# A change to a kernel

A Trainium2 kernel in raw Bass. Each change is traced through the code before it is run; then its result is given, and at the end why.

## The inputs

From the reference program:

~~~python
D_MODEL = 1024
BATCH = 1
SEQ = 256
DEPTH = 1
HEAD_DIM = 64
BRANCH_WIDTH = D_MODEL // 2
N_BRANCHES = 4
N_HEADS = BRANCH_WIDTH // HEAD_DIM
SSM_HEADS = N_HEADS
SSM_GROUPS = 2
SSM_STATE = 128
SSM_CONV = 4
SSM_CHUNK = 256
SSM_BC = SSM_GROUPS * SSM_STATE
SSM_CONV_DIM = BRANCH_WIDTH + 2 * SSM_BC
MOBA_BLOCK = 256
MOBA_TOPK = 3
MOBA_Q_CHUNK = 64
FOX_Q_BLOCK = 128
SWA_WINDOW = 128
SWA_KV_HEADS = 2
REL_BUCKETS = 32
REL_MAX_EXACT = REL_BUCKETS // 2
REL_MAX_DISTANCE = 1024
N_BIAS_HEADS = 2 * N_HEADS
D_FF = 256 * math.ceil(8 * D_MODEL / 3 / 256)
NORM_EPS = 1e-6
SPLIT_SIZES = (
    BRANCH_WIDTH,
    SSM_CONV_DIM,
    SSM_HEADS,
    3 * BRANCH_WIDTH,
    3 * BRANCH_WIDTH,
    N_HEADS,
    BRANCH_WIDTH,
    2 * SWA_KV_HEADS * HEAD_DIM,
    N_BRANCHES * D_MODEL,
)
D_IN_PROJ = sum(SPLIT_SIZES)
SPLIT_POINTS = [int(v) for v in np.cumsum(SPLIT_SIZES)[:-1]]
DEPTH_2 = 2
N_MIXERS = 2
HG_HEADS = 8
HG_DK = D_MODEL // HG_HEADS
HG_CHUNK = 64
def setup_inputs(seed=0):
    out = dict(first_inputs(seed))
    for name, value in second_inputs(seed + 1).items():
        if name != "x":
            out[name + "_2"] = value
    return out
def setup_inputs(seed=0):
    import zlib
    import numpy as np
    out = dict(_drawn_inputs(seed))
    spreads = {}
    factors = {'conv_b': 3.041,
     'sinks': 2.7,
     'norm_mix_2': 2.747,
     'norm_ffn_2': 3.103,
     'norm_final_2': 8.113,
     'hgrn_lb_2': 7.265,
     'hgrn_norm_2': 4.163,
     'lru_conv_b_2': 8.106,
     'lru_ba_2': 64.0,
     'lru_bx_2': 60.647}
    for name, (base, spread) in spreads.items():
        noise = np.random.default_rng([zlib.crc32(name.encode()), seed]).standard_normal(out[name].shape)
        drawn = base * np.exp(spread * noise) if base else spread * noise
        out[name] = jnp.asarray(drawn.astype(out[name].dtype))
    for name, factor in factors.items():
        out[name] = (out[name] * factor).astype(out[name].dtype)
    return out
~~~

## The kernel

This version passes the check below. Parts that the changes do not touch are left out, as marked.

~~~python
import math
from contextlib import ExitStack
import numpy as np
import concourse.bass as bass
from concourse import mybir
f32 = mybir.dt.float32
f32r = mybir.dt.float32r
i32 = mybir.dt.int32
ACT = mybir.ActivationFunctionType
ALU = mybir.AluOpType
D = 1024
FF = 2816
# ... lines 13 to 42 left out
    def wait_ge(self, sem, value):
        if self.passed.get(sem.name, 0) < value:
            self.passed[sem.name] = value
            self.engine.wait_ge(sem, value)
# ... lines 47 to 54 left out
def build(nc, a):
    V, A, G, T, S = nc.vector, nc.scalar, nc.gpsimd, nc.tensor, nc.sync
    vq, aq, gq, tq, sq = Waits(V), Waits(A), Waits(G), Waits(T), Waits(S)
    with ExitStack() as root:
        def sem(name):
            return root.enter_context(nc.semaphore(name))
# ... lines 61 to 72 left out
        vec = sbuf(root, "vec", [128, 128])
# ... lines 74 to 76 left out
        banks = [root.enter_context(nc.psum_tensor(f"bank{i}", [128, 512], f32)) for i in range(8)]
# ... lines 78 to 118 left out
        uc = sbuf(lr, "uc", [128, 8, 256])
        ch = sbuf(lr, "ch", [128, 8, 256], f32r)
        cl = sbuf(lr, "cl", [128, 8, 256], f32r)
        rg = sbuf(lr, "rg", [128, 8, 256])
        ig = sbuf(lr, "ig", [128, 8, 256])
        aT = sbuf(lr, "aT", [128, 8, 256])
        th = sbuf(lr, "th", [128, 8, 256])
# ... lines 126 to 141 left out
        cst = ring[:, 0, 0, 0:40].rearrange("p (i n) -> p i n", n=8)
        l0, l1, lam = vec[:, 104:112], vec[:, 112:120], vec[:, 96:104]
# ... lines 144 to 156 left out
        unit_at = {}
# ... lines 158 to 160 left out
        def cols(key, w, n0, n, kc=8, k0=0):
            unit(key, [(0, n, w[k0 * 128:(k0 + kc) * 128, n0:n0 + n].rearrange("(c p) n -> p c n", p=128))], kc, n)
# ... lines 163 to 196 left out
        for j in range(2):
            cols(("d", j), w_in, 4624 + j * 256, 256)
        unit(("dk",), [(64 * j, 64, w_in[:, 5136 + (j // 2) * 64:5200 + (j // 2) * 64].rearrange("(c p) n -> p c n", p=128))
                       for j in range(4)], 8, 256)
        cols(("dv",), w_in, 5264, 128)
# ... lines 202 to 209 left out
        for j in range(4):
            cols(("hf", j), hw, 1024 + j * 256, 256)
            cols(("hq", j), hw, j * 256, 256)
# ... lines 213 to 217 left out
        ffn_units(1, fi[0], 0, fi[0], FF, fo[0])
        lw = a["lru_w_in_2"][0]
        def lru_gate_unit(h):
            blocks = slice(2 * h, 2 * h + 2)
            unit(("lg", h), [(256 * i, 256, a[name][0, blocks].rearrange("b (c p) n -> p (b c) n", p=128))
                             for i, name in enumerate(("lru_wx_2", "lru_wa_2"))], 4, 512)
        for j in range(4):
            cols(("lu", j), lw, 1024 + 256 * j, 256)
# ... lines 226 to 233 stand in the diff
        NU = len(units)
        raw_value, loads = [], [0] * NS
        for j, (pieces, _, _) in enumerate(units):
            loads[j % NS] += 16 * len(pieces)
            raw_value.append(loads[j % NS])
        starts = [unit_at[k] for k in (("g", 0, 0), ("hf", 0), ("g", 1, 0), ("lu", 0), ("g", 2, 0))] + [NU]
        def on_pool(j, h):
# ... lines 241 to 250 left out
        s_full = [sem(f"bank_full{b}") for b in range(8)]
# ... lines 252 to 259 left out
        s_arg, s_exp, s_vec = sem("exp_argument_set"), sem("exp_set"), sem("vec_done")
# ... lines 261 to 272 left out
        s_pad, s_uch, s_ucl = sem("pad_set"), sem("ch_set"), sem("cl_set")
        s_ax, s_aa, s_ti, s_tr, s_root, s_scan = (sem(n) for n in ("input_gate_set", "decay_set", "gated_input_set", "factor_set", "root_set", "scanned"))
        s_gel, s_gy, s_hs = sem("gelu_set"), sem("gated_set"), sem("lru_out_set")
# ... lines 276 to 278 left out
        def turn(key, b, fills=1):
            fills_of[b] += fills
            turns[key] = (b, evacuations[b], fills_of[b])
            evacuations[b] += 1
            return b
        def free(key):
            b, n, _ = turns[key]
            return s_evac[b], n
        def full(*key):
            b, _, n = turns[key]
            return s_full[b], n
        def evac(*key):
            b, n, _ = turns[key]
            return s_evac[b], n + 1
        def bank_of(*key):
            return banks[turns[key][0]]
        used = {}
# ... lines 296 to 332 left out
        def hi_set(j, h):
            return s_hi[j % NS][h], j // NS + 1
        def lo_set(j, h):
            return s_lo[j % NS][h], j // NS + 1
# ... lines 337 to 358 left out
        def evacuated(*key):
            return s_evac[turns[key][0]]
        def halves_of(by_token):
            return [[(s, i) if by_token else (i, s) for i in range(2)] for s in range(2)]
        def tensor_program():
            rotation, rot_banks, side = [0], [[0, 1, 2]], [0]
            def next_bank():
                rotation[0] += 1
                return rot_banks[0][(rotation[0] - 1) % len(rot_banks[0])]
            def still(out, j, m, xh, xl, ks, hi, lo, i0=0, first=True, last=True):
                wh, wl = whole(whi, j), whole(wlo, j)
# ... lines 370 to 385 left out
            def moving(out, j, t, xh, xl, ks, c0, n, hi, lo, first=True, last=True):
                wh, wl = whole(whi, j), whole(wlo, j)
                r, c = slice(128 * t, 128 * t + 128), slice(c0, c0 + n)
                half_k = units[j][1] // 2
                for i, k in enumerate(ks):
                    tq.wait_ge(*hi_set(j, i // half_k))
                    tq.wait_ge(*hi(k))
                    T.matmul(out, xh[:, k, r], wh[:, i, c], start=first and i == 0, stop=False)
                for i, k in enumerate(ks):
                    tq.wait_ge(*lo_set(j, i // half_k))
                    T.matmul(out, xh[:, k, r], wl[:, i, c], start=False, stop=False)
                for i, k in enumerate(ks):
                    tq.wait_ge(*lo(k))
# ... lines 399 to 402 left out
            def project_columns(key, e, tiles=2):
                j = unit_at[key]
                b = turn(("col", *key), next_bank())
                tq.wait_ge(*free(("col", *key)))
                for m in range(2):
                    t = still(banks[b][:, 256 * m:256 * m + 256], j, m, hh, hl, range(8), *of_norm(e))
                t.then_inc(s_full[b], 1)
                used[j, 0] = used[j, 1] = full("col", *key)
            def project_tokens(key, e, between=None):
                bs = [turn(("tok", *key, 0), next_bank()), turn(("tok", *key, 1), next_bank(), 2)]
                for part in range(2):
                    j = unit_at[(*key, part)]
                    for t in range(2):
                        if part == 0:
                            tq.wait_ge(*free(("tok", *key, t)))
                        tok = moving(banks[bs[t]][:, :], j, t, hh, hl, range(4 * part, 4 * part + 4), 0, 512, *of_norm(e),
                                     first=part == 0, last=part == 1)
                        if t == 1 or part == 1:
                            tok.then_inc(s_full[bs[t]], 1)
                    b, _, n = turns["tok", *key, 1]
                    used[j, 0] = used[j, 1] = (s_full[b], n - 1 + part)
                    if between is not None:
                        between(part)
            def transposes(c, e):
                for n in range(2):
                    b = turn(("tr", e, 2 * c + n), 4 + 2 * n + c)
                    for k in range(2):
                        for t in range(2):
                            col = 512 * c + 256 * n + 128 * k
                            tq.wait_ge(*hn_set(e, 2 * c + t))
                            tq.wait_ge(*free(("tr", e, 2 * c + n)))
                            tok = T.transpose(banks[b][:, 256 * k + 128 * t:256 * k + 128 * t + 128], hn[:, t, col:col + 128], ident[:, :])
                    tok.then_inc(s_full[b], 1)
            def project_pair(keys, e):
                js = [unit_at[key] for key in keys]
                bs = [turn(("col", *key), next_bank(), 2) for key in keys]
                for part in range(2):
                    for i, j in enumerate(js):
                        for m in range(2):
                            if part == 0:
                                tq.wait_ge(*free(("col", *keys[i])))
                            tok = still(banks[bs[i]][:, 256 * m:256 * m + 256], j, m, hh, hl, range(4 * part, 4 * part + 4),
                                        *of_norm(e), i0=4 * part, first=part == m == 0, last=part == m == 1)
                        tok.then_inc(s_full[bs[i]], 1)
                        used[j, part] = (s_full[bs[i]], turns["col", *keys[i]][2] - 1 + part)
                        if part == 1 and i == 0:
                            turn(("fac", e), 4)
                            tq.wait_ge(s_diag, SPREAD[e] + 2)
                            tq.wait_ge(*free(("fac", e)))
                            for t in range(2):
                                tok = T.matmul(banks[4][:, 128 * t:128 * t + 128], diag[:, t, :], ident[:, :], start=True, stop=True)
# ... lines 454 to 460 stand in the diff
                    for t, c in halves[s]:
                        b, name = 4 + 2 * t + c, ("add", e, t, c)
                        if n == 0:
                            turn(name, b, n_units if b == 7 else 1)
                            tq.wait_ge(*free(name))
                        tok = moving(banks[b][:, :], j, t, xh, xl, [2 * n, 2 * n + 1], 512 * c, 512, hi, lo,
                                     first=n == 0, last=n == n_units - 1)
                        if b == 7 or n == n_units - 1:
# ... lines 469 to 484 stand in the diff
                for t, c in halves[1]:
                    turn(("sq", e, t, c), 4 + 2 * t + c, 0)
            for t in range(2):
                for c in range(2):
                    turn(("sq", 0, t, c), 4 + 2 * t + c, 0)
            for t in range(2):
                for c in range(2):
                    b = turn(("tr", 0, 2 * t + c), 4 + 2 * t + c)
                    tq.wait_ge(*hn_set(0, 2 * t + c))
                    tq.wait_ge(s_diag, t + 1)
                    tq.wait_ge(*free(("tr", 0, 2 * t + c)))
# ... lines 496 to 498 left out
                    tok.then_inc(s_full[b], 1)
            project_columns(("xbc", 0), 0)
            turn(("vec",), 6)
            tq.wait_ge(s_small, 256)
            tq.wait_ge(*const("ident"))
            tq.wait_ge(*free(("vec",)))
            T.transpose(banks[6][:, 0:120], vrows, ident[0:120, 0:120]).then_inc(s_full[6], 1)
            turn(("u",), 7)
            tq.wait_ge(*free(("u",)))
            T.matmul(banks[7][0:16, 0:384], rb[:, 0:16], rb[:, 16:400], start=True, stop=True).then_inc(s_full[7], 1)
            for j in range(1, 4):
                project_columns(("xbc", j), 0)
            j = unit_at["dtf",]
            b = turn(("dtf",), next_bank())
            tq.wait_ge(*free(("dtf",)))
            for t in range(2):
                tok = moving(banks[b][:, 16 * t:16 * t + 16], j, t, hh, hl, range(8), 0, 16, *of_norm(0))
            tok.then_inc(s_full[b], 1)
# ... lines 517 to 520 left out
            for tt in range(2):
                b = turn(("xst", tt), 4 + tt)
                tq.wait_ge(*free(("xst", tt)))
# ... lines 524 to 526 left out
                tok.then_inc(s_full[b], 1)
            for g in range(2):
# ... lines 529 to 531 left out
                tq.wait_ge(*free(("cb", g)))
                T.matmul(banks[b][:, 0:256], bt[:, 0:128], ct[:, 0:256], start=True, stop=True)
                T.matmul(banks[b][:, 256:384], bt[:, 128:256], ct[:, 128:256], start=True, stop=True).then_inc(s_full[b], 1)
# ... lines 535 to 537 left out
            tq.wait_ge(*free(("nac",)))
            T.matmul(banks[4][:, 0:8], tri[:, 0, 0:128], aa[:, 0, :], start=True, stop=True)
            T.matmul(banks[4][:, 8:16], tri[:, 0, 128:256], aa[:, 0, :], start=True, stop=False)
            T.matmul(banks[4][:, 8:16], tri[:, 1, 128:256], aa[:, 1, :], start=False, stop=True).then_inc(s_full[4], 1)
            project_tokens(("cv",), 0)
            def mamba_decay(h):
# ... lines 544 to 546 left out
                tq.wait_ge(*free(("dec", h)))
# ... lines 548 to 550 left out
                T.matmul(banks[b][:, 256:384], ident[:, :], negu[:, :], start=False, stop=True).then_inc(s_full[b], 1)
# ... lines 552 to 675 left out
            def level(j, i):
# ... lines 677 to 684 left out
                tq.wait_ge(*free(("lev", j, i)))
# ... lines 686 to 693 left out
                tok.then_inc(s_full[b], 1)
# ... lines 695 to 697 left out
            def outputs(g2):
                for tt in range(2):
# ... lines 700 to 706 left out
                    tq.wait_ge(*free(("oo", g2, tt)))
                    for i in range(4):
                        hd = 4 * g2 + i
                        vs, out = slice(128 * hd, 128 * hd + 128), banks[b][:, 128 * i:128 * i + 128]
# ... lines 711 to 713 left out
                    tok.then_inc(s_full[b], 1)
            def turn_outputs(cs):
                for c in cs:
                    b = turn(("tr", 4, c), c % 2)
                    tq.wait_ge(*free(("tr", 4, c)))
# ... lines 719 to 723 left out
                    tok.then_inc(s_full[b], 1)
# ... lines 725 to 731 left out
                for name in ("hv", "hg"):
                    project_tokens((name, g2), 3, lambda part: levels(name, g2, part))
                if g2 == 0:
                    levels("rest", 0)
                    outputs(0)
            turn_outputs((0, 1))
            levels("rest", 1)
# ... lines 739 to 775 stand in the diff
            def split(j, h):
                if j >= NU or (j, h) in done:
                    return
                done.add((j, h))
                aq.wait_ge(s_raw[j % NS][h], raw_value[j])
                if j >= NS:
                    aq.wait_ge(*used[j - NS, h])
# ... lines 783 to 787 left out
            def use(key, ahead=NS - 1):
                split_to(unit_at[key] + ahead)
            def columns(key, dst, func, scale=1.0):
                use(key)
                b = bank_of("col", *key)
                aq.wait_ge(*full("col", *key))
                A.activation(dst, two(b[:, :]), func, scale=scale).then_inc(evacuated("col", *key), 1)
            def tokens(key, dst, func, scale=(1.0, 1.0)):
                use((*key, 0))
                use((*key, 1))
                for t in range(2):
                    aq.wait_ge(*full("tok", *key, t))
                    A.activation(dst[:, t, :], bank_of("tok", *key, t)[:, :], func, scale=scale[t]).then_inc(evacuated("tok", *key, t), 1)
            def square(e, t, c):
                aq.wait_ge(*free(("sq", e, t, c)))
                A.activation(bank_of("sq", e, t, c)[:, :], x[:, t, 512 * c:512 * c + 512], ACT.Square, scale=1.0 / 32,
                             accum_out=st[:, 2 * t + c:2 * t + c + 1]).then_inc(evacuated("sq", e, t, c), 1)
            def turned(c, e):
                for n in range(2):
                    q = 2 * c + n
                    aq.wait_ge(*full("tr", e, q))
                    A.activation(hh[:, 2 * q:2 * q + 2, :], two(bank_of("tr", e, q)[:, :]), ACT.Copy).then_inc(s_hh, 1)
            def project_pair(keys, e, bc, evacs):
# ... lines 811 to 815 left out
                A.activation(bc[:, :], banks[4][:, 0:256], ACT.Copy).then_inc(evacuated("fac", e), 1)
# ... lines 817 to 820 left out
            def add_product(key, n_units, e, by_token=False, before_last=None, again=None):
                for n in range(n_units):
                    use((*key, n), min(2, n_units - 1 - n))
                if before_last is not None:
                    before_last()
                for s in range(2):
                    if s == 1:
                        j = unit_at[(*key, n_units - 1)]
                        split_to(j + 1)
                        split(j + 2, 0)
                        if e != 8:
                            turned(0, e)
                    for t, c in halves_of(by_token)[s]:
                        square(e, t, c)
                    if again is not None:
                        for t in range(2):
                            y = again[:, t, :]
                            aq.wait_ge(s_y1, 2 * s + t + 1)
                            A.activation(y, y, ACT.Square, scale=1.0 / 32,
                                         accum_out=st[:, 16 + 2 * t + s:17 + 2 * t + s]).then_inc(s_y2, 1)
# ... lines 841 to 851 left out
            def conv_first(dst, src, c, w0, b0, ready, first_set):
                aq.wait_ge(*ready)
                A.activation(dst, src[:, c, 0:256], ACT.Identity, scale=vec[:, w0 + c:w0 + c + 1],
                             bias=vec[:, b0 + c:b0 + c + 1]).then_inc(first_set, 1)
# ... lines 856 to 938 left out
            def attention(n, fills, rest):
                slot = ATT[n][5]
                def exponents(h):
                    s = h % 2
                    lg, pr = ring[:, 0, s, :], ring[:, 1, s, :]
# ... lines 944 to 986 left out
            for c in range(4):
                sl = slice(2 * c, 2 * c + 2)
# ... lines 989 to 1008 left out
            def f_of(j):
                sl = slice(2 * j, 2 * j + 2)
                aq.wait_ge(*evac("col", "hf", j))
                A.activation(kT[:, sl, :], fT[:, sl, :], ACT.Sigmoid, scale=-1.0)
                A.activation(fT[:, sl, :], fT[:, sl, :], ACT.Sigmoid).then_inc(s_fsig, 1)
# ... lines 1014 to 1017 left out
            def levels(*key):
                for j, i in LEVEL.get(key, []):
                    if i == 8:
                        aq.wait_ge(*full("lev", j, 8))
                        A.activation(S01[:, 2 * j:2 * j + 2, :], bank_of("lev", j, 8)[:, 0:256].rearrange("p (h t) -> p h t", h=2),
                                     ACT.Copy).then_inc(evacuated("lev", j, 8), 1)
            def tokens_of(name, g2):
                factors = (factor(3, 0), factor(3, 1))
                sl = slice(512 * g2, 512 * g2 + 512)
# ... lines 1027 to 1029 left out
                for t in range(2):
                    key = ("tok", name, g2, t)
                    aq.wait_ge(*full(*key))
                    if name == "hv":
                        A.activation(vt[:, t, sl], bank_of(*key)[:, :], ACT.Copy, scale=factors[t]).then_inc(evacuated(*key), 1)
                    else:
                        A.activation(sgt[:, t, sl], bank_of(*key)[:, :], ACT.Silu, scale=factors[t]).then_inc(evacuated(*key), 1)
            def outputs(g2):
                for tt in range(2):
                    aq.wait_ge(*full("oo", g2, tt))
                    for i in range(4):
                        t = A.activation(hn[:, tt, 512 * g2 + 128 * i:512 * g2 + 128 * i + 128], bank_of("oo", g2, tt)[:, 128 * i:128 * i + 128],
                                         ACT.Square, accum_out=mstat[:, 8 * tt + 4 * g2 + i:8 * tt + 4 * g2 + i + 1])
                    t.then_inc(s_osq, 1)
            def turn_outputs(cs):
                for c in cs:
                    aq.wait_ge(*full("tr", 4, c))
                    aq.wait_ge(*used[unit_at["hg", 1, 1], 1])
                    A.activation(hh[:, 2 * c:2 * c + 2, :], two(bank_of("tr", 4, c)[:, :]), ACT.Copy).then_inc(s_hh, 1)
# ... lines 1049 to 1063 left out
            levels("rest", 1)
            outputs(1)
            add_product(("ho",), 4, 5, before_last=lambda: turn_outputs((2, 3)))
            feed_forward(1, 5, 6)
            def conv_start(j):
                for c in (2 * j, 2 * j + 1):
                    conv_first(uc[:, c, :], up, c, 40, 72, evac("col", "lu", j), s_conv0)
            def conv_round(j):
# ... lines 1072 to 1125 stand in the diff
            done = set()
            own = own_v
            def split(j, h):
                if j >= NU or (j, h) in done:
                    return
                done.add((j, h))
                if on_pool(j, h):
                    return
                vq.wait_ge(*hi_set(j, h))
# ... lines 1135 to 1139 left out
            def use(key, ahead=NS - 1):
                split_to(unit_at[key] + ahead)
            def by_row(e, t, c, row):
                h = slice(512 * c, 512 * c + 512)
                V.tensor_tensor(hn[:, t, h], x[:, t, h], wrow[:, row % 2, h], ALU.mult).then_inc(s_hn, 1)
            def mean_of(name, e, t, c):
                col = 2 * t
                vq.wait_ge(*evac("sq", e, t, c))
                V.tensor_scalar(name, st[:, col:col + 1], st[:, col + 1:col + 2], EPS, ALU.add, ALU.add).then_inc(s_var, 1)
            def turned(c, e):
                for n in range(2):
                    q = 2 * c + n
                    sl = slice(2 * q, 2 * q + 2)
                    vq.wait_ge(*hh_set(e, 2 * q))
                    V.tensor_tensor(hl[:, sl, :], two(bank_of("tr", e, q)[:, :]), hh[:, sl, :].bitcast(f32),
                                    ALU.subtract).then_inc(evacuated("tr", e, q), 1)
# ... lines 1156 to 1169 left out
            def scaled(dst, key, e, bc):
                vq.wait_ge(*full("col", *key))
                vq.wait_ge(*evac("fac", e))
                V.tensor_tensor(dst, two(bank_of("col", *key)[:, :]), bc[:, :].rearrange("p (o t) -> p o t", o=1).broadcast_to([128, 2, 256]),
                                ALU.mult).then_inc(evacuated("col", *key), 1)
            def add_product(key, n_units, e, ef=None, by_token=False, before_last=None, again=None):
# ... lines 1176 to 1179 left out
                for s in range(2):
# ... lines 1181 to 1187 left out
                    for t, c in halves_of(by_token)[s]:
                        b, xc = bank_of("add", e, t, c), x[:, t, 512 * c:512 * c + 512]
                        vq.wait_ge(*full("add", e, t, c))
                        if ef is None:
                            V.tensor_tensor(xc, xc, b[:, :], ALU.add).then_inc(evacuated("add", e, t, c), 1)
                        else:
                            V.scalar_tensor_tensor(xc, b[:, :], factor(ef, t), xc, ALU.mult, ALU.add).then_inc(evacuated("add", e, t, c), 1)
# ... lines 1195 to 1215 left out
                    elif s == 1:
# ... lines 1217 to 1219 left out
                        for t in range(2):
# ... lines 1221 to 1225 left out
                            V.tensor_scalar(f, f, f1[t], EPS, ALU.mult, ALU.add).then_inc(s_var, 1)
# ... lines 1227 to 1235 left out
            for t in range(2):
                if t == 1:
                    split_to(0)
                for c in range(2):
                    h = (slice(0, 128), slice(4 * c, 4 * c + 4), slice(128 * t, 128 * t + 128))
                    vq.wait_ge(s_hh, 2 * t + c + 1)
                    V.tensor_tensor(hl[h], bank_of("tr", 0, 2 * t + c)[:, :].rearrange("p (k t) -> p k t", k=4), hh[h].bitcast(f32),
                                    ALU.subtract).then_inc(evacuated("tr", 0, 2 * t + c), 1)
            def conv_taps(dst, src, c, w0, n):
# ... lines 1245 to 1248 left out
                V.scalar_tensor_tensor(dst, src[:, c, 3:259], vec[:, w0 + 24 + c:w0 + 25 + c], dst, ALU.mult, ALU.add).then_inc(s_conv, 1)
# ... lines 1250 to 1257 left out
            V.tensor_tensor(y0, bank_of("dtf")[:, 0:32].rearrange("p (t n) -> p t n", n=16), bias16, ALU.add).then_inc(evacuated("dtf"), 1)
# ... lines 1259 to 1262 left out
            def softplus(y, tmp, y_set, n):
# ... lines 1264 to 1267 left out
                vq.wait_ge(*own.mark(V.tensor_scalar(z, e, 2.0, None, ALU.add)))
# ... lines 1269 to 1272 left out
                for k in (15, 13, 11, 9, 7, 5, 3):
                    vq.wait_ge(*own.mark(V.scalar_tensor_tensor(p, p, 1.0 / k, q, ALU.add, ALU.mult)))
                vq.wait_ge(*own.mark(V.scalar_tensor_tensor(p, p, 1.0, z, ALU.add, ALU.mult)))
                vq.wait_ge(*own.mark(V.tensor_scalar(e, y, 0.0, None, ALU.max)))
                return own.mark(V.scalar_tensor_tensor(e, p, 2.0, e, ALU.mult, ALU.add))
            vq.wait_ge(*evac("vec"))
            m = own.mark(V.tensor_tensor(cst[:, 0, :], l0, l1, ALU.max))
            vq.wait_ge(*m)
            V.tensor_tensor(cst[:, 1, :], l0, cst[:, 0, :], ALU.subtract)
            V.tensor_tensor(cst[:, 2, :], l1, cst[:, 0, :], ALU.subtract).then_inc(s_arg, 1)
            vq.wait_ge(s_exp, 1)
            vq.wait_ge(*own.mark(V.tensor_tensor(cst[:, 0, :], cst[:, 1, :], cst[:, 2, :], ALU.add)))
            vq.wait_ge(*own.mark(V.reciprocal(cst[:, 0, :], cst[:, 0, :])))
            V.tensor_tensor(l0, cst[:, 1, :], cst[:, 0, :], ALU.mult)
            vq.wait_ge(*own.mark(V.tensor_tensor(l1, cst[:, 2, :], cst[:, 0, :], ALU.mult)))
# ... lines 1288 to 1295 stand in the diff
            vq.wait_ge(*sp_set)
            V.tensor_tensor(aa, dtf[:, 1, :, 0:8], am[:, 0, 0:1, :].broadcast_to([128, 2, 8]), ALU.mult).then_inc(s_a, 1)
            for j in range(4):
                use(("c", j))
            for tt in range(2):
                vq.wait_ge(*evac("xst", tt))
                V.tensor_tensor(xdt[:, tt, :].rearrange("p (h d) -> p h d", d=64), xst[:, tt, :].rearrange("p (h d) -> p h d", d=64),
                                dtf[:, 1, tt, 0:8].rearrange("p (h o) -> p h o", o=1).broadcast_to([128, 8, 64]), ALU.mult).then_inc(s_xdt, 1)
            vq.wait_ge(*full("nac"))
            V.tensor_scalar(nac, banks[4][:, 0:16].rearrange("p (t n) -> p t n", n=8), -1.0, None, ALU.mult).then_inc(evacuated("nac"), 1)
# ... lines 1306 to 1310 left out
            for h in range(8):
# ... lines 1312 to 1317 left out
                if h >= 2:
                    b, _, last = turns["y", 1]
                    vq.wait_ge(s_full[b], last - 8 + h - 1)
# ... lines 1321 to 1330 left out
            for tt in range(2):
                vq.wait_ge(*own_ym)
                vq.wait_ge(*full("y", 1))
                V.tensor_tensor(ym[:, tt, :], ym[:, tt, :], banks[6 + tt][:, :], ALU.add).then_inc(evacuated("y", tt), 1)
# ... lines 1335 to 1337 left out
            for tt in range(2):
                sc = st[:, 8 + tt:9 + tt]
                vq.wait_ge(s_ysq, tt + 1)
                V.tensor_scalar(sc, sc, 1.0 / 512, EPS, ALU.mult, ALU.add).then_inc(s_var, 1)
# ... lines 1342 to 1345 left out
            def branch(i, j):
                use(("br", i, j))
                for half_ in range(2):
# ... lines 1349 to 1353 left out
                    if i == 0:
                        V.scalar_tensor_tensor(ac, ga, 1.0, bv_, ALU.add, ALU.mult).then_inc(evacuated(*key), 1)
                    else:
                        V.scalar_tensor_tensor(ga, ga, 1.0, bv_, ALU.add, ALU.mult).then_inc(evacuated(*key), 1)
# ... lines 1358 to 1363 left out
            def fill(what):
# ... lines 1365 to 1369 left out
                elif what[0] == "ym":
                    for c in range(2):
                        sl = slice(2 * c, 2 * c + 2)
# ... lines 1373 to 1377 left out
            def attention(n, fills, rest):
                window, slot = ATT[n][4:]
                def logits(h):
                    s, b = h % 2, bank_of("s", n, h)
                    lg, w = ring[:, 0, s, :], window(h)
# ... lines 1383 to 1390 left out
                    for t, (c0, c1, w0) in enumerate(((0, 128, 128), (128, 384, 0))):
                        tok = V.tensor_tensor_reduce(out=lg[:, c0:c1], in0=b[:, c0:c1], in1=w[:, w0:256], op0=ALU.add, op1=ALU.max,
                                                     scale=1.0, scalar=sinks[:, h:h + 1] if n == 3 else -3e38, accum_out=mx[:, t:t + 1])
# ... lines 1394 to 1427 left out
            for c in range(4):
                sl = slice(2 * c, 2 * c + 2)
# ... lines 1430 to 1458 left out
            def f_of(j):
                sl = slice(2 * j, 2 * j + 2)
# ... lines 1461 to 1470 left out
            def level(j, i):
# ... lines 1472 to 1491 left out
                V.copy_predicated(Ss[:, 4 * j:4 * j + 4, :], lev[:, 7 - i:8 - i, :].broadcast_to([128, 4, 128]),
                                  b[:, :].rearrange("p (i t) -> p i t", i=4)).then_inc(evacuated("lev", j, i), 1)
# ... lines 1494 to 1496 left out
            def outputs(g2):
                for tt in range(2):
# ... lines 1499 to 1501 left out
                    V.tensor_scalar(mcol, mcol, 1.0 / 128, EPS, ALU.mult, ALU.add).then_inc(s_var, 1)
# ... lines 1503 to 1507 left out
                    t.then_inc(evacuated("oo", g2, tt), 1)
            def turn_outputs(cs):
                for c in cs:
                    sl = slice(2 * c, 2 * c + 2)
                    vq.wait_ge(*hh_set(4, 2 * c))
                    V.tensor_tensor(hl[:, sl, :], two(bank_of("tr", 4, c)[:, :]), hh[:, sl, :].bitcast(f32),
                                    ALU.subtract).then_inc(evacuated("tr", 4, c), 1)
# ... lines 1515 to 1522 left out
            for t in range(2):
                for h in range(2):
                    cs = slice(512 * h, 512 * h + 512)
# ... lines 1526 to 1537 left out
            add_product(("ho",), 4, 5, before_last=lambda: turn_outputs((2, 3)))
# ... lines 1539 to 1541 left out
                scaled(up[:, 2 * j:2 * j + 2, 3:259], ("lu", j), 6, bc_lr)
            def y_of(j):
                scaled(yg[:, 2 * j:2 * j + 2, :], ("ly", j), 6, bc_lr)
            def conv_unit(j):
                sl = slice(2 * j, 2 * j + 2)
                for c in (2 * j, 2 * j + 1):
                    conv_taps(uc[:, c, :], up, c, 40, 8 + c + 1)
                vq.wait_ge(s_uch, j + 1)
# ... lines 1550 to 1562 stand in the diff
                t.then_inc(s_scan, 1)
            def gated(n):
                sl = slice(2 * n, 2 * n + 2)
                vq.wait_ge(s_gel, n + 1)
                vq.wait_ge(s_scan, n + 1)
                V.tensor_tensor(yg[:, sl, :], yg[:, sl, :], ig[:, sl, :], ALU.mult).then_inc(s_gy, 1)
# ... lines 1569 to 1601 stand in the diff
            add_product(("lo",), 4, 7)
            feed_forward(2, 7, 8)
        def gpsimd_program():
            done = set()
            def split_to(j):
                for i in range(j + 1):
                    split(i)
            def split(j):
                if j >= NU or j in done:
                    return
                done.add(j)
                if on_pool(j, 1):
                    gq.wait_ge(*hi_set(j, 1))
                    G.tensor_tensor(half_of(wlo, j, 1), half_of(raw, j, 1), half_of(whi, j, 1).bitcast(f32), ALU.subtract).then_inc(s_lo[j % NS][1], 1)
            def use(key, ahead=NS - 1):
                split_to(unit_at[key] + ahead)
            def power(col, name, n=1):
                gq.wait_ge(s_var, VAR[name])
                return G.tensor_tensor(col, col, half[:, 0:n], ALU.pow)
            def load_row(i):
                out, src = row_in(i)
                G.dma_start(out, src).then_inc(s_row[i % 2], 16)
            def diagonal(t, base, step):
                gq.wait_ge(*own_p.mark(G.memset(t[:, :], 0.0)))
                return G.affine_select(out=t[:, :], in_=t[:, :], compare_op=ALU.not_equal, fill=1.0, base=base,
                                       pattern=[[step, 128]], channel_multiplier=1)
            def triangle(t, fill, step=1):
                return G.affine_select(out=t, in_=t, compare_op=ALU.is_ge, fill=fill, base=0, pattern=[[step, 128]], channel_multiplier=-step)
            diagonal(ident, 0, -1).then_inc(s_const, 1)
            diagonal(flip, -127, 1).then_inc(s_const, 1)
            G.memset(half[:, :], -0.5).then_inc(s_const, 1)
            G.memset(xbc[:, :, 0:3], 0.0).then_inc(s_const, 1)
            gq.wait_ge(*const("half"))
# ... lines 1635 to 1637 left out
            gq.wait_ge(*hn_set(0, 3))
# ... lines 1639 to 1642 left out
            gq.wait_ge(*m)
# ... lines 1644 to 1646 left out
            gq.wait_ge(*own_p.mark(G.memset(trf[:, :], 1.0)))
            triangle(trf[:, 0:128], 0.0)
            triangle(trf[:, 128:256], 0.0).then_inc(s_const, 1)
            gq.wait_ge(*own_p.mark(G.memset(wfox[:, :], 0.0)))
            triangle(wfox[:, 128:256], NEG, -1).then_inc(s_const, 1)
            gq.wait_ge(*own_p.mark(G.memset(negu[:, :], 0.0)))
            triangle(negu[:, :], NEG).then_inc(s_const, 1)
            use(("xbc", 0))
            gq.wait_ge(*evac("u"))
            G.dma_start(a["u_scratch"], rb[0:16, 16:400]).then_inc(s_u, 16)
# ... lines 1657 to 1659 left out
            gq.wait_ge(s_yn, 2)
            load_row(3)
            def fill(what):
                if what[0] == "bv":
                    use((*what, 1))
                elif what[0] == "ym":
                    gq.wait_ge(s_u, 16)
                    gq.wait_ge(*evac("ym", 0))
# ... lines 1668 to 1678 left out
            def add_product(key, n_units, e, twice=False):
                for n in range(n_units):
                    use((*key, n), min(2, n_units - 1 - n))
                j = unit_at[(*key, n_units - 1)]
                if e == 8:
                    for t in range(2):
                        power(st[:, 10 + t:11 + t], ("n", 8, t)).then_inc(s_pow, 1)
                    return
                split_to(j + 1)
                if not twice:
                    for t in range(2):
                        power(factor(e, t), ("n", e, t)).then_inc(s_pow, 1)
                    if e != 7:
                        gq.wait_ge(*hn_set(e, 3))
                        load_row(ROW[e] + 2)
                else:
                    for t in range(2):
                        power(st[:, 10 + t:11 + t], ("first", t)).then_inc(s_pow, 1)
                    for t in range(2):
                        f = factor(e, t)
                        gq.wait_ge(*own_p.mark(power(f, ("n", e, t))))
                        G.tensor_tensor(f, f, st[:, 10 + t:11 + t], ALU.mult).then_inc(s_pow, 1)
# ... lines 1701 to 1707 left out
            def products(j):
                gq.wait_ge(s_f, j + 1)
                for m in (2, 4, 8, 16, 32, 64):
                    pair = totals(j, m // 2).rearrange("p (n o) -> p n o", o=2)
                    t = G.tensor_tensor(totals(j, m).rearrange("p (n o) -> p n o", o=1), pair[:, :, 0:1], pair[:, :, 1:2], ALU.mult)
                    if m < 64:
                        gq.wait_ge(*own_p.mark(t))
                t.then_inc(s_tot, 1)
            def scaled_gate(g2):
                sl = slice(512 * g2, 512 * g2 + 512)
                for t in range(2):
                    gq.wait_ge(*evac("tok", "hg", g2, t))
                    gq.wait_ge(s_hgw, 32)
                    G.tensor_tensor(sgt[:, t, sl].rearrange("p (h v) -> p h v", v=128), sgt[:, t, sl].rearrange("p (h v) -> p h v", v=128),
                                    nw[:, :].rearrange("p (o v) -> p o v", o=1).broadcast_to([128, 4, 128]), ALU.mult).then_inc(s_g, 1)
            for t in range(2):
                for c in range(2):
                    gq.wait_ge(*full("add", 3, t, c))
            gq.wait_ge(s_y2, 4)
            G.dma_start(lev[:, :, :], a["c_levels"]).then_inc(s_hgw, 16)
            G.dma_start(nw[:, :], a["hgrn_norm_2"].broadcast_to([128, 128])).then_inc(s_hgw, 16)
            G.memset(Ss[:, :, :], 0.0).then_inc(s_z, 1)
            split_to(unit_at["hf", 0] + 3)
# ... lines 1731 to 1735 left out
            gq.wait_ge(s_x1, 4)
# ... lines 1737 to 1739 left out
                use(("hv", g2, 1))
                use(("hg", g2, 1))
                scaled_gate(g2)
                for tt in range(2):
                    power(mstat[:, 8 * tt + 4 * g2:8 * tt + 4 * g2 + 4], ("o", g2, tt), 4).then_inc(s_pow, 1)
            add_product(("ho",), 4, 5)
            feed_forward(1, 6)
            for t in range(2):
# ... lines 1748 to 1764 stand in the diff
        def sync_program():
            S.dma_start(x[:, 0, :], a["x"][0, 0:128, :]).then_inc(s_x[0], 16)
            out, src = row_in(0)
            S.dma_start(out, src).then_inc(s_row[2], 16)
            S.dma_start(x[:, 1, :], a["x"][0, 128:256, :]).then_inc(s_x[1], 16)
            def load(j, h):
                pieces, kc, _ = units[j]
                dst = half_of(raw, j, h)
                if j >= NS:
                    sq.wait_ge(*lo_set(j - NS, h))
                for c0, w, src in pieces:
                    S.dma_start(dst[:, :, c0:c0 + w], src[:, kc // 2 * h:kc // 2 * h + kc // 2, :]).then_inc(s_raw[j % NS][h], 16)
# ... lines 1777 to 1827 left out
~~~

## The check

Each version is built for the chip and then run in the instruction-level simulator with its race detector on. The run must end, and the outputs must be finite and agree with the reference within bounds. A version can fail by a data race, a semaphore race, a deadlock, NaN or inf, wrong values, a read of memory that it has not written, or a refusal by the build. The simulator fills memory that was never written with NaN and refuses most reads of bytes that still belong to an earlier tile.

## Change 1, to the kernel above

~~~diff
--- before.py
+++ after.py
@@ -226,8 +226,8 @@
         cols(("ly", 0), lw, 0, 256)
         lru_gate_unit(0)
         cols(("ly", 1), lw, 256, 256)
+        cols(("ly", 2), lw, 512, 256)
         lru_gate_unit(1)
-        cols(("ly", 2), lw, 512, 256)
         cols(("ly", 3), lw, 768, 256)
         out_units("lo", a["lru_w_out_2"][0])
         ffn_units(2, fi[1], 0, fi[1], FF, fo[1])
@@ -454,7 +454,7 @@
                             tok.then_inc(s_full[4], 1)
                     if part == 0:
                         transposes(1, e)
-            def add_product(key, n_units, xh, xl, hi, lo, e, by_token=False, before_last=None):
+            def add_product(key, n_units, xh, xl, hi, lo, e, by_token=False, before_last=None, tail=3):
                 halves = halves_of(by_token)
                 def part(n, s):
                     j = unit_at[(*key, n)]
@@ -469,16 +469,16 @@
                             tok.then_inc(s_full[b], 1)
                     if s == 1:
                         used[j, 0] = used[j, 1] = (s_full[7], turns["add", e, 1, 1][2] - n_units + n + 1)
-                for n in range(n_units - 3):
+                for n in range(n_units - tail):
                     part(n, 0)
                     part(n, 1)
-                for n in range(n_units - 3, n_units):
+                for n in range(n_units - tail, n_units):
                     if before_last is not None and n == n_units - 2:
                         before_last()
                     part(n, 0)
                 for t, c in halves[0]:
                     turn(("sq", e, t, c), 4 + 2 * t + c, 0)
-                for n in range(n_units - 3, n_units):
+                for n in range(n_units - tail, n_units):
                     if n == n_units - 1 and e != 8:
                         transposes(0, e)
                     part(n, 1)
@@ -739,37 +739,38 @@
             outputs(1)
             add_product(("ho",), 4, hh, hl, *of_norm(4), 5, before_last=lambda: turn_outputs((2, 3)))
             feed_forward(1, 5, 6)
-            def lru_gates(h):
-                u = unit_at["lg", h]
+            def lru_gates(n):
+                u, z = unit_at["lg", n // 2], n % 2
                 wh, wl = whole(whi, u), whole(wlo, u)
                 for i in range(2):
-                    for n in (2 * h, 2 * h + 1):
-                        b = turn(("lg", i, n), next_bank())
-                        for z in range(2):
-                            tq.wait_ge(*hi_set(u, z))
-                            tq.wait_ge(*lo_set(u, z))
-                        tq.wait_ge(s_ucl, n + 1)
-                        tq.wait_ge(*free(("lg", i, n)))
-                        for dd in range(2):
-                            c, out = slice(256 * i + 128 * dd, 256 * i + 128 * dd + 128), banks[b][:, 256 * dd:256 * dd + 256]
-                            for k in (2 * n, 2 * n + 1):
-                                T.matmul(out, wh[:, k - 4 * h, c], ch[:, k, :], start=k == 2 * n, stop=False)
-                                T.matmul(out, wh[:, k - 4 * h, c], cl[:, k, :], start=False, stop=False)
-                                tok = T.matmul(out, wl[:, k - 4 * h, c], ch[:, k, :], start=False, stop=k == 2 * n + 1)
-                        tok.then_inc(s_full[b], 1)
-                used[u, 0] = used[u, 1] = full("lg", 1, 2 * h + 1)
+                    b = turn(("lg", i, n), next_bank())
+                    tq.wait_ge(*hi_set(u, z))
+                    tq.wait_ge(*lo_set(u, z))
+                    tq.wait_ge(s_ucl, n + 1)
+                    tq.wait_ge(*free(("lg", i, n)))
+                    for dd in range(2):
+                        c, out = slice(256 * i + 128 * dd, 256 * i + 128 * dd + 128), banks[b][:, 256 * dd:256 * dd + 256]
+                        for k in (2 * n, 2 * n + 1):
+                            w = 2 * z + k % 2
+                            T.matmul(out, wh[:, w, c], ch[:, k, :], start=k == 2 * n, stop=False)
+                            T.matmul(out, wh[:, w, c], cl[:, k, :], start=False, stop=False)
+                            tok = T.matmul(out, wl[:, w, c], ch[:, k, :], start=False, stop=k == 2 * n + 1)
+                    tok.then_inc(s_full[b], 1)
+                used[u, z] = full("lg", 1, n)
             project_pair([("lu", 0), ("lu", 1)], 6)
             rot_banks[0] = list(range(8))
             project_columns(("lu", 2), 6)
             project_columns(("lu", 3), 6)
             project_columns(("ly", 0), 6)
             lru_gates(0)
+            lru_gates(1)
             project_columns(("ly", 1), 6)
-            lru_gates(1)
             project_columns(("ly", 2), 6)
+            lru_gates(2)
             project_columns(("ly", 3), 6)
+            lru_gates(3)
             rot_banks[0] = [0, 1, 2, 3]
-            add_product(("lo",), 4, ch, cl, lambda k: (s_hs, k // 2 + 1), lambda k: (s_hs, k // 2 + 1), 7)
+            add_product(("lo",), 4, ch, cl, lambda k: (s_hs, k // 2 + 1), lambda k: (s_hs, k // 2 + 1), 7, tail=2)
             feed_forward(2, 7, 8)
         def scalar_program():
             done = set()
@@ -1072,54 +1073,66 @@
                 sl = slice(2 * j, 2 * j + 2)
                 aq.wait_ge(s_conv, 8 + 2 * j + 2)
                 A.activation(ch[:, sl, :], uc[:, sl, :], ACT.Copy).then_inc(s_uch, 1)
-            def conv_unit(j):
-                conv_start(j)
-                conv_round(j)
-            def lru_gates(h):
-                use(("lg", h))
+            def lru_gates(n):
                 for i, (dst, b0) in enumerate(((ig, 88), (rg, 80))):
-                    for n in (2 * h, 2 * h + 1):
-                        aq.wait_ge(*full("lg", i, n))
-                        for dd in range(2):
-                            c = 2 * n + dd
-                            t = A.activation(dst[:, c, :], bank_of("lg", i, n)[:, 256 * dd:256 * dd + 256], ACT.Sigmoid,
-                                             bias=vec[:, b0 + c:b0 + c + 1])
-                        t.then_inc(evacuated("lg", i, n), 1)
-                for c in range(4 * h, 4 * h + 4):
-                    aq.wait_ge(*evac("lg", 1, c // 2))
-                    A.activation(aT[:, c, :], rg[:, c, :], ACT.Exp, scale=vec[:, 96 + c:97 + c])
-                    A.activation(th[:, c, :], rg[:, c, :], ACT.Tanh, scale=vec[:, 120 + c:121 + c]).then_inc(s_aa, 1)
+                    aq.wait_ge(*full("lg", i, n))
+                    aq.wait_ge(s_vec, 1)
+                    for dd in range(2):
+                        c = 2 * n + dd
+                        t = A.activation(dst[:, c, :], bank_of("lg", i, n)[:, 256 * dd:256 * dd + 256], ACT.Tanh, scale=0.5,
+                                         bias=vec[:, b0 + c:b0 + c + 1])
+                    t.then_inc(evacuated("lg", i, n), 1)
+                aq.wait_ge(*evac("lg", 1, n))
+                for c in (2 * n, 2 * n + 1):
+                    A.activation(aT[:, c, :], rg[:, c, :], ACT.Exp, scale=vec[:, 96 + c:97 + c], bias=vec[:, 96 + c:97 + c])
+                    t = A.activation(th[:, c, :], rg[:, c, :], ACT.Tanh, scale=vec[:, 120 + c:121 + c], bias=vec[:, 120 + c:121 + c])
+                t.then_inc(s_aa, 1)
             def root_of(n):
                 sl = slice(2 * n, 2 * n + 2)
                 aq.wait_ge(s_tr, n + 1)
-                A.activation(rg[:, sl, :], rg[:, sl, :], ACT.Sqrt).then_inc(s_root, 1)
+                A.activation(rg[:, sl, :], rg[:, sl, :], ACT.Sqrt, scale=0.25).then_inc(s_root, 1)
             def gelu(n):
                 sl = slice(2 * n, 2 * n + 2)
                 aq.wait_ge(*evac("col", "ly", n))
                 A.activation(yg[:, sl, :], yg[:, sl, :], ACT.Gelu_apprx_tanh).then_inc(s_gel, 1)
             def gated(n):
-                gelu(n)
                 sl = slice(2 * n, 2 * n + 2)
                 aq.wait_ge(s_gy, n + 1)
-                aq.wait_ge(*used[unit_at["lg", 1], 1])
+                aq.wait_ge(*full("lg", 1, n))
                 A.activation(ch[:, sl, :], yg[:, sl, :], ACT.Copy).then_inc(s_uch, 1)
             project_pair([("lu", 0), ("lu", 1)], 6, bc_lr, [lambda: None, lambda: None])
+            conv_start(0)
+            conv_start(1)
             use(("lu", 2))
-            conv_unit(0)
+            conv_round(0)
+            conv_start(2)
             use(("lu", 3))
-            conv_unit(1)
+            conv_round(1)
+            conv_start(3)
             use(("ly", 0))
+            use(("lg", 0))
             lru_gates(0)
-            conv_unit(2)
-            conv_unit(3)
             use(("ly", 1))
+            conv_round(2)
             lru_gates(1)
             use(("ly", 2))
-            for n in range(4):
-                root_of(n)
+            conv_round(3)
+            root_of(0)
+            root_of(1)
+            use(("lg", 1))
             use(("ly", 3))
             for n in range(4):
-                gated(n)
+                gelu(n)
+            gated(0)
+            gated(1)
+            use(("lo", 0))
+            lru_gates(2)
+            lru_gates(3)
+            use(("lo", 1))
+            root_of(2)
+            root_of(3)
+            gated(2)
+            gated(3)
             add_product(("lo",), 4, 7)
             feed_forward(2, 7, 8)
         def vector_program():
@@ -1288,8 +1301,9 @@
             m = own.mark(V.tensor_scalar(cst[:, 4, :], lam, -1.0, None, ALU.mult))
             m = softplus(cst[:, 4, :], [cst[:, i, :] for i in range(4)], m, 2)
             vq.wait_ge(*m)
-            V.tensor_scalar(lam, cst[:, 0, :], -8.0, None, ALU.mult)
-            V.tensor_scalar(vec[:, 120:128], cst[:, 0, :], 8.0, None, ALU.mult).then_inc(s_vec, 1)
+            V.tensor_scalar(lam, cst[:, 0, :], -4.0, None, ALU.mult)
+            V.tensor_scalar(vec[:, 80:96], vec[:, 80:96], 0.5, None, ALU.mult)
+            V.tensor_scalar(vec[:, 120:128], cst[:, 0, :], 4.0, None, ALU.mult).then_inc(s_vec, 1)
             sp_set = softplus(y0, [dtf[:, i, :, :] for i in range(1, 5)], y0_set, 3)
             vq.wait_ge(s_exp, 4)
             vq.wait_ge(*own.mark(V.tensor_scalar(ae, ae, -1.0, None, ALU.mult)))
@@ -1550,13 +1564,13 @@
                 V.tensor_tensor(cl[:, sl, :], uc[:, sl, :], ch[:, sl, :].bitcast(f32), ALU.subtract).then_inc(s_ucl, 1)
             def input_factor(n):
                 sl = slice(2 * n, 2 * n + 2)
-                vq.wait_ge(s_aa, 2 * n + 2)
+                vq.wait_ge(s_aa, n + 1)
+                V.scalar_tensor_tensor(ig[:, sl, :], ig[:, sl, :], 1.0, uc[:, sl, :], ALU.add, ALU.mult)
                 vq.wait_ge(*own.mark(V.tensor_tensor(rg[:, sl, :], aT[:, sl, :], aT[:, sl, :], ALU.mult)))
                 V.scalar_tensor_tensor(rg[:, sl, :], rg[:, sl, :], 1.0, th[:, sl, :], ALU.add, ALU.mult).then_inc(s_tr, 1)
             def scan(n):
                 sl = slice(2 * n, 2 * n + 2)
                 vq.wait_ge(s_root, n + 1)
-                vq.wait_ge(s_ti, n + 1)
                 vq.wait_ge(*own.mark(V.tensor_tensor(rg[:, sl, :], rg[:, sl, :], ig[:, sl, :], ALU.mult)))
                 for c in (2 * n, 2 * n + 1):
                     t = V.tensor_tensor_scan(ig[:, c, :], aT[:, c, :], rg[:, c, :], 0.0, ALU.mult, ALU.add)
@@ -1569,33 +1583,35 @@
                 vq.wait_ge(s_uch, 4 + n + 1)
                 V.tensor_tensor(cl[:, sl, :], yg[:, sl, :], ch[:, sl, :].bitcast(f32), ALU.subtract).then_inc(s_hs, 1)
             project_pair([("lu", 0), ("lu", 1)], 6, [lambda: u_of(0), lambda: u_of(1)])
+            conv_unit(0)
             use(("lu", 2))
             u_of(2)
-            conv_unit(0)
+            conv_unit(1)
             use(("lu", 3))
             u_of(3)
-            conv_unit(1)
             use(("ly", 0))
+            conv_unit(2)
             y_of(0)
             use(("lg", 0))
-            conv_unit(2)
+            use(("ly", 1))
+            y_of(1)
             conv_unit(3)
+            use(("ly", 2))
             input_factor(0)
             input_factor(1)
-            use(("ly", 1))
-            y_of(1)
+            y_of(2)
             use(("lg", 1))
+            scan(0)
+            scan(1)
+            y_of(3)
+            use(("ly", 3))
+            gated(0)
+            gated(1)
+            use(("lo", 0))
             input_factor(2)
             input_factor(3)
-            use(("ly", 2))
-            y_of(2)
-            scan(0)
-            scan(1)
-            use(("ly", 3))
-            y_of(3)
+            use(("lo", 1))
             scan(2)
-            gated(0)
-            gated(1)
             scan(3)
             gated(2)
             gated(3)
@@ -1748,17 +1764,7 @@
                 for c in range(2):
                     gq.wait_ge(*full("add", 6, t, c))
             G.memset(up[:, :, 0:3], 0.0).then_inc(s_pad, 1)
-            def gated_input(h):
-                for n in (2 * h, 2 * h + 1):
-                    sl = slice(2 * n, 2 * n + 2)
-                    gq.wait_ge(*evac("lg", 0, n))
-                    gq.wait_ge(s_ucl, n + 1)
-                    G.tensor_tensor(ig[:, sl, :], ig[:, sl, :], uc[:, sl, :], ALU.mult).then_inc(s_ti, 1)
-            use(("lg", 0))
-            gated_input(0)
-            use(("lg", 1))
-            gated_input(1)
-            use(("ly", 3))
+            use(("lo", 0))
             add_product(("lo",), 4, 7)
             feed_forward(2, 8)
             gq.wait_ge(s_u, 16)
~~~

### Trace

1. Hunks in order.
 - Unit list: `("ly", 2)` now precedes `lru_gate_unit(1)`. Numbered from lu0=0: lu 0-3, ly0=4, lg0=5, ly1=6, ly2=7, lg1=8, ly3=9, lo 10-13.
 - PE `add_product` gets `tail`, and ("lo",) passes `tail=2` (banks 4-7, `used`).
 - PE `lru_gates(n)`: one chunk pair per call, per-half waits and per-half `used[u, z]`, new call order.
 - ACT: gates by Tanh at scale 0.5, Exp and Tanh with bias, one `s_aa` increment per n, Sqrt scale 0.25, `gated` waits `full("lg", 1, n)`, new order.
 - Vector, vec columns: lam and 120:128 use 4 instead of 8, and 80:96 is halved in place.
 - Vector, gates: `input_factor` forms the gated input in `ig`, `s_ti` wait dropped, new order.
 - Pool: `gated_input` removed, `use(("lo", 0))` instead.

2. Do the values still agree? sigmoid(z) = (1 + tanh(z/2))/2. The activation computes tanh(0.5·psum + bias), and columns 80:96 hold half biases, covering both `b0` 80 and 88. With t in `rg`, r = (1+t)/2, so exp(-8·sp·r) = exp(-4sp·t - 4sp): scale and bias are both column 96+c, now -4sp. The tanh argument 8·sp·r is 4sp·t + 4sp, column 120+c. (1+a²)·tanh = 1-a² holds as before. `ig` becomes (1+tanh)·uc, twice the gated input, and Sqrt of 0.25 times its input gives half the root. The factors cancel. At t = -1 the fused affine gives 0, so the root has no negative input there. The arithmetic closes.

3. Are vec 80:96 ready? Vector passes `vq.wait_ge(*evac("vec"))` before this block, so the in-place halving follows the fill. Its other printed consumer would be the gates. `conv_first` with b0=72 reads 72..79 only. ACT runs `aq.wait_ge(s_vec, 1)` before the first gate activation, and the increment sits on the last of the three Vector writes. ScalarE and VectorE queues are strict FIFO in the Trainium skill's PSUM page, and the increment comes from the youngest write. Closed.

4. Weight index. For n=3: u=lg1, z=1, k=6,7, w=2, 3. The old index k-4h gives 6-4=2 and 7-4=3. n=0: w=0,1; n=2: z=0, k=4,5, w=0,1. Half z of a four-chunk unit holds chunks 2z, 2z+1, so `hi_set(u, z)` and `lo_set(u, z)` cover exactly what is read. Half size is 2·512 = 1024 elements, as for 4·256 in an eight-chunk unit, so halves overlay halves. `used[u, z] = full("lg", 1, n)` follows both i loops, and the last matmul carries the increment. Releasing half 0 before half 1 is safe.

5. The dropped `s_ti`: who orders `ig`? ACT writes `ig` then `rg`, then aT and th, with `t.then_inc(s_aa, 1)` on the final Tanh. Vector waits `s_aa` n+1; counts 1..4 match four calls. Vector writes `ig`, then `rg` under `own.mark`, then `rg` with `s_tr`. ACT waits `s_tr`, posts `s_root`, and Vector waits `s_root` before reading `ig`, so the same-engine read after write goes through a semaphore chain. `uc` was written before the `s_conv`/`s_uch` round trip of that j. No hole here. All operands are SBUF fp32, and Pool loses work rather than gaining an operand.

6. Can the ch/cl overwrite race with PE? `gated(n)` on ACT writes ch[2n:2n+2] after `full("lg", 1, n)`; PE's gate n reads only those chunks, for both i. Vector writes cl after `s_uch` 5+n, which follows that ACT write. `s_uch` numbering: rounds 0..3 give 1..4, and every gated call comes later on ACT, giving 5..8. Ordered.

7. Banks. After `rot_banks[0] = list(range(8))` the turns are p0=lu2, p1=lu3, p2=ly0, p3,p4=gate 0, p5,p6=gate 1, p7=ly1, p8=ly2, p9,p10=gate 2, p11=ly3, p12,p13=gate 3. Reuses: p8 after lu2, p9 after lu3, p10 after ly0, p11 and p12 after gate 0, p13 after gate 1. Each goes through `free`. p0..p7 need the pair, factor and transposed banks, which earlier Vector/ACT work evacuates. No bank is written before its reader posts.

8. Deadlock, first part. For any NS, `use(key)` ends at unit key+NS-1 and therefore waits for `used` and lo of unit key-1.
 - Vector `conv_unit(0)` now precedes its `use(("lu", 2))` and waits `s_uch` 1. ACT's `conv_round(0)` stands after `use(("lu", 2))`, which needs lu1 used and its lo made, both from the pair. Free.
 - Vector conv 1 needs ACT `conv_start(1)` (done early) and round 1, after `use(("lu", 3))`: lu2 used. Free.
 - ACT `conv_start(3)` needs u_of(3), ahead of Vector's conv 2.

9. Deadlock, middle. Vector conv 2 waits `s_uch` 3. ACT reaches `conv_round(2)` after `use(("lg", 0))` (ly0 full; half 0 of its lo came with Vector `use(("lu", 2))`, half 1 with Pool's split), gate 0, and `use(("ly", 1))`, which needs both halves of lg0 used, hence PE gate 1. PE gate 1 needs `s_ucl` 2 from conv 1 (already past), half 1 of the lo of lg0 from Pool's split, and banks p5, p6, none waiting for ACT's gate 0. So it advances. Vector's taps of conv 2 precede its wait. Conv 3 waits round 3, behind ACT gate 1 and `use(("ly", 2))`: ly1 full, half 0 of whose lo came with Vector `use(("ly", 0))`, half 1 with Pool's split. `input_factor(0)`, (1) need `s_aa` 1, 2, already posted by then.

10. Deadlock, end. ACT `use(("lg", 1))` needs ly2: p8 is lu2's bank, evacuated. ACT `use(("ly", 3))` needs both halves of lg1, thus PE gate 2, ly3 and gate 3. Those need `s_ucl` 3, 4, lo of units 8 and 9 (half 0 from Vector's `use(("ly", 1))` and `use(("ly", 2))`, half 1 from Pool's split), and banks of lu3, ly0, gate 0 and gate 1, all free. ACT `gelu(3)` needs Vector `y_of(3)`, which stands before Vector's `use(("ly", 3))`. `use(("lo", 0))` needs ly3 full. Then `use(("lo", 1))` needs lo0 used by PE: part(0,0) and part(0,1) want `s_hs` 1 from `gated(0)` and banks 4-7. Gate 3 may hold one of these, but ACT evacuates gates 2 and 3 before this use. Vector's `input_factor(3)` needs `s_aa` 4, also earlier on ACT. No cycle appears.

11. `tail=2`: the order is (0,0),(0,1),(1,0),(1,1),(2,0),(3,0),(2,1),(3,1). Part n needs `s_hs` n+1, starts at n==0 and stops at n==3 per bank. Bank 7 increments in order 0,1,2,3, matching `- n_units + n + 1`. Squares of half 0 still come after (3,0), and the transpose hook stays at n=3. Other callers keep 3. Units 11 and 13 are released no later than before.

12. Pool: the pad memset stays before `use(("lo", 0))`. Its splits wait at most for hi sets, reaching lo2's, which ACT makes before needing anything of lo1. The line where `s_pad` is awaited is left out; the first `u_of` still leads all conv starts, so its position does not move. `on_pool` and NS are also left out, and steps 8-10 do not depend on them.

13. Weighing: no fault was found in values, counts or order. The riskiest new access is ACT's early overwrite of ch[2n:2n+2] while PE has gates 2 and 3 outstanding. `aq.wait_ge(*full("lg", 1, n))` closes it. The remaining risk is a cycle through unprinted split code in `project_pair`. The forecast is a pass.

Verdict before the run: it passes the check (chance of passing: 90 in 100).

### Result

The version passed the check. It also gave the right result on a Trainium2 chip.

## Why change 1 passed

A near version deadlocked:

~~~text
DeadlockException: Deadlock detected!
simulate(): machine quiescent with 67 timeline(s) still parked — deadlock:
  core 0 I-10612: parked on SemWait { wait: SyncWait { sync_type: semaphore, id: 131, ant_name: Some("bank_evacuated5"), wait_mode: sem_ge_imm, wait_value: Some(43), wait_reg: None }, receive_overhead_ns: 8 }
  core 0 I-12477: parked on SemWait { wait: SyncWait { sync_type: semaphore, id: 191, ant_name: Some("ch_set"), wait_mode: sem_ge_imm, wait_value: Some(1), wait_reg: None }, receive_overhead_ns: 7 }
[cut]
~~~

From that version to this one:

~~~diff
--- before.py
+++ after.py
@@ -1105,9 +1105,9 @@
             conv_start(1)
             use(("lu", 2))
+            conv_round(0)
             conv_start(2)
-            conv_round(0)
             use(("lu", 3))
+            conv_round(1)
             conv_start(3)
-            conv_round(1)
             use(("ly", 0))
             use(("lg", 0))
~~~

The easiest place to break was the interleaving of the up-convolution between ScalarE and VectorE, both in-order queues (PSUM page). `conv_start(2)` waits `evac("col", "lu", 2)`, which Vector posts in `u_of(2)`. This change puts Vector's `conv_unit(0)` ahead of `u_of(2)`, and `conv_unit(0)` waits for `s_uch` to reach 1, posted only by ACT's `conv_round(0)`.

The line that keeps it right is `conv_round(0)`, issued before `conv_start(2)`. Vector then leaves `conv_unit(0)`, runs `u_of(2)`, and `conv_start(2)` can pass. The same holds one step on: `conv_round(1)` precedes `conv_start(3)`, which needs `u_of(3)`, behind `conv_unit(1)`.

In the near version `conv_start(2)` came first. ACT waited for the lu2 evacuation and Vector waited for round 0, a closed cycle. The message fits: I-12477 is parked on `ch_set` at 1, the first conv round. I-10612, parked on `bank_evacuated5` at 43, is likely ACT's wait in `conv_start(2)`; the message names neither the engine nor the key. The second swapped pair would close a similar cycle by the printed order, but the run never reached it (not run). The deciding rule, that a wait must not stand ahead of the increment its own producer needs, follows from the code's order and the in-order queues.

The trace in hindsight. The forecast was right. Step 8 decided it: it placed Vector's `s_uch` 1 wait against `conv_round(0)` and checked `conv_start(3)`. It never tested `conv_start(2)`, the exact place where the near version deadlocked.

Step 12 is false in "steps 8-10 do not depend on them". Step 9 takes half 0 of the lo of ly0, unit 4, from Vector's `use(("lu", 2))`, unit 2; with `ahead=NS - 1` that needs NS of at least 3, and NS is left out. Step 12's own "reaching lo2's" takes NS as 3, since unit 10 must reach unit 12.

Step 13 is false in saying that ACT overwrites `ch` while PE has gates 2 and 3 outstanding. By steps 8 and 10, ACT's `use(("ly", 3))`, which stands before `gated(0)`, already waits for both halves of lg1 to be used, and so for PE's gates 2 and 3.

The pass settles step 13's doubt about unprinted split code in `project_pair`, and the unseen `s_pad` wait of step 12, for the simulated run.

To carry over. When two in-order engines' programs are re-interleaved, check every moved call's wait, not only the first and last: find the increment that meets it and confirm that nothing ahead of that increment on the other engine waits for a call still behind the moved one.
